# A change to a kernel

A Trainium2 kernel in Tile. Each change is traced through the code before it is run; then its result is given, and at the end why.

## The inputs

From the reference program:

~~~python
D_MODEL = 1024
BATCH = 1
SEQ = 1024
DEPTH = 1
PLE_DIM = 256
POOL_GROUPS = 4
POOL_WIDTH = D_MODEL // 2
POOL_GROUP_DIM = POOL_WIDTH // POOL_GROUPS
POOL_WINDOWS = (2, 4, 8, 16)
MAX_WINDOW = 16
LRU_WIDTH = D_MODEL
LRU_HEADS = 8
LRU_HEAD_DIM = LRU_WIDTH // LRU_HEADS
CONV_WIDTH = 4
LRU_C = 8.0
N_BRANCHES = 2
D_FF = ((8 * D_MODEL // 3 + 255) // 256) * 256
RMS_EPS = 1e-6
IN_COLS = POOL_WIDTH + 2 * LRU_WIDTH + N_BRANCHES * D_MODEL
kernel_name = "hybrid_pool_rglru_gated_block"
_drawn_inputs = setup_inputs
def setup_inputs(seed: int = 0) -> dict:
    key = jax.random.key(seed)
    ks = jax.random.split(key, 32)
    f32 = jnp.float32
    nrm = lambda k, shape, fan_in: jax.random.normal(k, shape, f32) * (fan_in ** -0.5)
    gain = lambda k, shape: 1.0 + 0.02 * jax.random.normal(k, shape, f32)
    small = lambda k, shape: 0.02 * jax.random.normal(k, shape, f32)
    u = jax.random.uniform(ks[14], (DEPTH, LRU_WIDTH), f32, 0.9, 0.999)
    s = u ** (1.0 / LRU_C)
    lru_lambda = jnp.log(s) - jnp.log1p(-s)
    return {
        "x": jax.random.normal(ks[0], (BATCH, SEQ, D_MODEL), f32),
        "p": jax.random.normal(ks[1], (DEPTH, BATCH, SEQ, PLE_DIM), f32),
        "norm1_g": gain(ks[2], (DEPTH, D_MODEL)),
        "w_in": nrm(ks[3], (DEPTH, D_MODEL, IN_COLS), D_MODEL),
        "b_gate": small(ks[4], (DEPTH, N_BRANCHES, D_MODEL)),
        "pool_w": nrm(ks[5], (DEPTH, POOL_GROUPS, POOL_GROUP_DIM, POOL_GROUP_DIM), POOL_GROUP_DIM),
        "pool_scale": 1.0 + 0.1 * jax.random.normal(ks[6], (DEPTH, POOL_WIDTH), f32),
        "pool_proj": nrm(ks[7], (DEPTH, POOL_WIDTH, D_MODEL), POOL_WIDTH),
        "conv_w": nrm(ks[8], (DEPTH, CONV_WIDTH, LRU_WIDTH), CONV_WIDTH),
        "conv_b": small(ks[9], (DEPTH, LRU_WIDTH)),
        "w_rg": nrm(ks[10], (DEPTH, LRU_HEADS, LRU_HEAD_DIM, LRU_HEAD_DIM), LRU_HEAD_DIM),
        "b_rg": small(ks[11], (DEPTH, LRU_HEADS, LRU_HEAD_DIM)),
        "w_ig": nrm(ks[12], (DEPTH, LRU_HEADS, LRU_HEAD_DIM, LRU_HEAD_DIM), LRU_HEAD_DIM),
        "b_ig": small(ks[13], (DEPTH, LRU_HEADS, LRU_HEAD_DIM)),
        "lru_lambda": lru_lambda,
        "lru_proj": nrm(ks[15], (DEPTH, LRU_WIDTH, D_MODEL), LRU_WIDTH),
        "w_out": nrm(ks[16], (DEPTH, D_MODEL, D_MODEL), D_MODEL),
        "norm2_g": gain(ks[17], (DEPTH, D_MODEL)),
        "w_ffn_in": nrm(ks[18], (DEPTH, D_MODEL, 2 * D_FF), D_MODEL),
        "w_ffn_out": nrm(ks[19], (DEPTH, D_FF, D_MODEL), D_FF),
        "ple_norm_g": gain(ks[20], (DEPTH, D_MODEL)),
        "w_ple_gate": nrm(ks[21], (DEPTH, D_MODEL, D_MODEL), D_MODEL),
        "w_ple_proj": nrm(ks[22], (DEPTH, PLE_DIM, D_MODEL), PLE_DIM),
        "final_g": gain(ks[23], (D_MODEL,)),
    }
def setup_inputs(seed=0):
    import zlib
    import numpy as np
    out = dict(_drawn_inputs(seed))
    spreads = {}
    factors = {'norm1_g': 5.045,
     'b_gate': 8.0,
     'b_rg': 8.0,
     'b_ig': 8.0,
     'norm2_g': 4.582,
     'ple_norm_g': 8.0,
     'final_g': 2.904}
    for name, (base, spread) in spreads.items():
        noise = np.random.default_rng([zlib.crc32(name.encode()), seed]).standard_normal(out[name].shape)
        drawn = base * np.exp(spread * noise) if base else spread * noise
        out[name] = __import__('jax').numpy.asarray(drawn.astype(out[name].dtype))
    for name, factor in factors.items():
        out[name] = (out[name] * factor).astype(out[name].dtype)
    return out
~~~

## The kernel

This version passes the check below.

~~~python
from contextlib import ExitStack
import concourse.bass as bass
import concourse.tile as tile
from concourse import mybir
from concourse._compat import with_exitstack
F32 = mybir.dt.float32
F32R = mybir.dt.float32r
AF = mybir.ActivationFunctionType
ALU = mybir.AluOpType
ET = mybir.EngineType
P = 128
D = 1024
T = 1024
H = 512
KD = D // P
DFF = 2816
NJ = DFF // P
PLE = 256
KP = PLE // P
NG = 4
NH = 8
EPS = 1e-6
LRU_C = 8.0
WSLOT = KD * P
FF_BLOCKS = ((0, 6), (6, 12), (12, 17), (17, 22))
C_G1, C_BG, C_PS, C_CW, C_CB, C_BR, C_BI, C_LAM, C_G2, C_G3, C_GF = (
    0, 8, 24, 28, 60, 68, 76, 84, 92, 100, 108)
NCONST = 116
@with_exitstack
def hybrid_block(ctx: ExitStack, tc: tile.TileContext, xT, pT, vec, w_in, w_rgig, w_pool,
                 w_pproj, w_lru, w_out, w_fin, w_fout, w_pg, w_pp, outT):
    nc = tc.nc
    act, dve, pool, pe = nc.scalar, nc.vector, nc.gpsimd, nc.tensor
    cp = ctx.enter_context(tc.tile_pool(name="cp", bufs=1))
    wp = ctx.enter_context(tc.tile_pool(name="wp", bufs=1))
    ap_ = ctx.enter_context(tc.tile_pool(name="ap", bufs=1))
    pp = ctx.enter_context(tc.tile_pool(name="pp", bufs=4, space=bass.MemoryType.PSUM))
    ctx.enter_context(tc.manual_schedule(engines={ET.PE, ET.SP}))
    NA = 42
    def at(name, dt=F32):
        return ap_.tile([P, T], dt, name=name, tag="a", bufs=NA)
    def ps():
        return pp.tile([P, T], F32, name="ps", tag="ps")
    cv = cp.tile([P, NCONST], F32, name="cv")
    nc.sync.dma_start(cv, vec)
    ones = cp.tile([P, P], F32, name="ones")
    pool.memset(ones, 1.0 / D)
    epsc = cp.tile([P, 1], F32, name="epsc")
    pool.memset(epsc, EPS)
    icnt = cp.tile([P, 16], F32, name="icnt")
    for t in range(16):
        pool.memset(icnt[:, t:t + 1], 1.0 / (t + 1))
    def col(base, i):
        return cv[:, base + i:base + i + 1]
    def split_l(dst, x, h):
        dve.tensor_tensor(dst, x, h.bitcast(F32), ALU.subtract)
    def split(x, name):
        h = at(name + "h", F32R)
        lo = at(name + "l", F32R)
        act.copy(h, x)
        split_l(lo, x, h)
        return h, lo
    def split_scaled(x, scale, name):
        h = at(name + "h", F32R)
        lo = at(name + "l", F32R)
        act.activation(h, x, AF.Copy, scale=scale)
        dve.scalar_tensor_tensor(lo, x, scale, h.bitcast(F32), ALU.mult, ALU.subtract)
        return h, lo
    order = []
    ready = {}
    state = {"next": 0}
    def load_next():
        key, src, kk = order[state["next"]]
        state["next"] += 1
        raw = wp.tile([P, WSLOT], F32, name="wr", tag="wr", bufs=2)
        wh = wp.tile([P, WSLOT], F32R, name="wh", tag="wh", bufs=3)
        wl = wp.tile([P, WSLOT], F32R, name="wl", tag="wl", bufs=3)
        n = kk * P
        nc.sync.dma_start(raw[:, :n], src)
        act.copy(wh[:, :n], raw[:, :n])
        split_l(wl[:, :n], raw[:, :n], wh[:, :n])
        ready[key] = (wh, wl)
    def weights(key):
        while key not in ready:
            load_next()
        ahead = 2
        idx = next(i for i, o in enumerate(order) if o[0] == key)
        while state["next"] < len(order) and state["next"] <= idx + ahead:
            load_next()
        return ready.pop(key)
    def mm(out, w, xs, k0=0, wcol=None):
        wh, wl = w
        n = len(xs)
        for k, (xh, xl) in enumerate(xs):
            c = (k0 + k) * P
            a, b = wh[:, c:c + P], wl[:, c:c + P]
            for wt, xt, first, last in ((a, xh, k == 0, False), (a, xl, False, False),
                                        (b, xh, False, k == n - 1)):
                for s in (0, H):
                    pe.matmul(out[:, s:s + H], wt, xt[:, s:s + H], start=first, stop=last)
    def add_square(x, ss, first, name):
        if first:
            act.activation(ss, x, AF.Square)
        else:
            sq = at("sq" + name)
            act.activation(sq, x, AF.Square)
            dve.tensor_add(ss, ss, sq)
    def rstd_of(ss, name):
        m = ps()
        for s in (0, H):
            pe.matmul(m[:, s:s + H], ones, ss[:, s:s + H], start=True, stop=True)
        r = at("r" + name)
        t = at("rt" + name)
        act.activation(t, m, AF.Sqrt, bias=epsc)
        dve.reciprocal(r, t)
        dve.tensor_mul(t, r, r)
        dve.scalar_tensor_tensor(t, m, EPS, t, ALU.add, ALU.mult)
        dve.tensor_scalar(t, t, -0.5, 1.5, ALU.mult, ALU.add)
        dve.tensor_mul(r, r, t)
        return r
    ZP, ZL, ZG, ZS = 0, 4, 12, 20
    order += [(("in", ZL + c), w_in[ZL + c], KD) for c in (0, 1)]
    for c in range(NH):
        order.append((("in", ZG + c), w_in[ZG + c], KD))
        if c + 2 < NH:
            order.append((("in", ZL + c + 2), w_in[ZL + c + 2], KD))
        order.append((("rgig", c), w_rgig[c], 2))
    order += [(("in", ZS + 8), w_in[ZS + 8], KD), (("in", ZS + 9), w_in[ZS + 9], KD)]
    for m in range(KD):
        order.append((("lru", m), w_lru[m], KD))
        if m + 2 < KD:
            order.append((("in", ZS + 8 + m + 2), w_in[ZS + 8 + m + 2], KD))
    order += [(("in", ZP + g), w_in[ZP + g], KD) for g in range(NG)]
    order += [(("in", ZS), w_in[ZS], KD), (("pool", 0), w_pool, NG), (("in", ZS + 1), w_in[ZS + 1], KD)]
    for m in range(KD):
        order.append((("pproj", m), w_pproj[m], NG))
        if m + 2 < KD:
            order.append((("in", ZS + m + 2), w_in[ZS + m + 2], KD))
    order += [(("out", m), w_out[m], KD) for m in range(KD)]
    ff_seq = []
    for b, (j0, j1) in enumerate(FF_BLOCKS):
        for j in range(j0, j1):
            if not (b > 0 and j == j0):
                ff_seq.append(("g", j))
            ff_seq.append(("u", j))
        if b + 1 < len(FF_BLOCKS):
            ff_seq.append(("g", j1))
        ff_seq += [("o", b, m) for m in range(KD)]
    for it in ff_seq:
        if it[0] == "g":
            order.append((it, w_fin[it[1]], KD))
        elif it[0] == "u":
            order.append((it, w_fin[NJ + it[1]], KD))
        else:
            j0, j1 = FF_BLOCKS[it[1]]
            order.append((it, w_fout[it[2], :, j0 * P:j1 * P], j1 - j0))
    for m in range(KD):
        order += [(("pp", m), w_pp[m], KP), (("pg", m), w_pg[m], KD)]
    ss = at("ss1")
    xs = []
    for k in range(KD):
        xk = at("x")
        nc.sync.dma_start(xk, xT[k])
        if k == 0:
            load_next()
            load_next()
        xs.append(split_scaled(xk, col(C_G1, k), "xg"))
        add_square(xk, ss, k == 0, "1")
    lam = cv[:, C_LAM:C_LAM + NH]
    sc = cp.tile([P, 8, NH], F32, name="sc")
    e_, d_, s_, s2, acc, mx, nsp, psp = (sc[:, i, :] for i in range(8))
    act.activation(e_, lam, AF.Abs)
    act.activation(e_, e_, AF.Exp, scale=-1.0)
    dve.tensor_scalar(d_, e_, 2.0, None, ALU.add)
    dve.reciprocal(d_, d_)
    dve.tensor_mul(s_, e_, d_)
    dve.tensor_mul(s2, s_, s_)
    dve.tensor_scalar(acc, s2, 1.0 / 17, 1.0 / 15, ALU.mult, ALU.add)
    for q in (13, 11, 9, 7, 5, 3, 1):
        dve.tensor_mul(acc, acc, s2)
        dve.tensor_scalar(acc, acc, 1.0 / q, None, ALU.add)
    dve.tensor_mul(acc, acc, s_)
    dve.tensor_scalar(mx, lam, -1.0, 0.0, ALU.mult, ALU.max)
    dve.scalar_tensor_tensor(acc, acc, 2.0, mx, ALU.mult, ALU.add)
    dve.tensor_scalar(nsp, acc, -LRU_C, None, ALU.mult)
    dve.tensor_scalar(psp, acc, LRU_C, None, ALU.mult)
    def z_of(key):
        z = ps()
        mm(z, weights(key), xs)
        return z
    zl_ps = {}
    w01 = [weights(("in", ZL + c)) for c in (0, 1)]
    for c in (0, 1):
        zl_ps[c] = ps()
    for k in range(KD):
        xh, xl = xs[k]
        for c in (0, 1):
            wh, wl = w01[c]
            a, b = wh[:, k * P:(k + 1) * P], wl[:, k * P:(k + 1) * P]
            for wt, xt, first, last in ((a, xh, k == 0, False), (a, xl, False, False),
                                        (b, xh, False, k == KD - 1)):
                for s in (0, H):
                    pe.matmul(zl_ps[c][:, s:s + H], wt, xt[:, s:s + H], start=first, stop=last)
    rstd1 = rstd_of(ss, "1")
    def conv(c):
        z = at("zl")
        dve.tensor_mul(z, zl_ps.pop(c), rstd1)
        xc = at("xc")
        dve.tensor_scalar(xc, z, col(C_CW, 3 * NH + c), col(C_CB, c), ALU.mult, ALU.add)
        for j in (2, 1, 0):
            d = 3 - j
            dve.scalar_tensor_tensor(xc[:, d:], z[:, :T - d], col(C_CW, j * NH + c), xc[:, d:],
                                     ALU.mult, ALU.add)
        return xc, split(xc, "xc")
    ys = []
    xcs = {}
    for c in range(NH):
        xcs[c] = conv(c) if c < 2 and c not in xcs else xcs[c]
        zg = z_of(("in", ZG + c))
        gl = at("gl")
        dve.tensor_mul(gl, zg, rstd1)
        act.activation(gl, gl, AF.Gelu_apprx_tanh)
        if c + 2 < NH:
            zl_ps[c + 2] = z_of(("in", ZL + c + 2))
        xc, xcp = xcs.pop(c)
        w = weights(("rgig", c))
        pr, pi = ps(), ps()
        mm(pr, w, [xcp], 0)
        mm(pi, w, [xcp], 1)
        if c + 1 < NH and c + 1 not in xcs:
            xcs[c + 1] = conv(c + 1)
        r = at("r")
        ig = at("ig")
        act.activation(r, pr, AF.Sigmoid, bias=col(C_BR, c))
        act.activation(ig, pi, AF.Sigmoid, bias=col(C_BI, c))
        th = at("th")
        act.activation(th, r, AF.Tanh, scale=psp[:, c:c + 1])
        act.activation(r, r, AF.Exp, scale=nsp[:, c:c + 1])
        q = at("q")
        act.activation(q, r, AF.Square)
        dve.scalar_tensor_tensor(th, q, 1.0, th, ALU.add, ALU.mult)
        dve.tensor_scalar(th, th, 0.0, None, ALU.max)
        act.activation(th, th, AF.Sqrt)
        pool.memset(th[:, 0:1], 1.0)
        dve.tensor_mul(ig, ig, xc)
        dve.tensor_mul(ig, ig, th)
        h = at("h")
        dve.tensor_tensor_scan(h, r, ig, 0.0, ALU.mult, ALU.add)
        dve.tensor_mul(gl, gl, h)
        ys.append(split(gl, "y"))
    def gate(i):
        z = z_of(("in", ZS + i))
        g = at("g")
        dve.tensor_mul(g, z, rstd1)
        act.activation(g, g, AF.Sigmoid, bias=col(C_BG, i))
        return g
    g1 = {m: gate(8 + m) for m in (0, 1)}
    t1 = []
    for m in range(KD):
        y = ps()
        mm(y, weights(("lru", m)), ys)
        g = g1.pop(m)
        dve.tensor_mul(g, g, y)
        t1.append(g)
        if m + 2 < KD:
            g1[m + 2] = gate(8 + m + 2)
    mixed = []
    pooled = []
    for gi in range(NG):
        w = 2 << gi
        zp_ps = z_of(("in", ZP + gi))
        z = at("zp")
        dve.tensor_mul(z, zp_ps, rstd1)
        cur = z
        for i in range(gi + 1):
            d = 1 << i
            nxt = at("ws")
            pool.tensor_copy(nxt[:, :d], cur[:, :d])
            dve.tensor_add(nxt[:, d:], cur[:, d:], cur[:, :T - d])
            cur = nxt
        dve.tensor_mul(cur[:, :w], cur[:, :w], icnt[:, :w])
        dve.tensor_sub(cur[:, :w], cur[:, :w], z[:, :w])
        dve.scalar_tensor_tensor(cur[:, w:], cur[:, w:], 1.0 / w, z[:, w:], ALU.mult, ALU.subtract)
        pooled.append(split(cur, "pl"))
    g0 = {0: gate(0)}
    wpl = weights(("pool", 0))
    g0[1] = gate(1)
    for gi in range(NG):
        mx_ps = ps()
        mm(mx_ps, wpl, [pooled[gi]], gi)
        mixed.append(split_scaled(mx_ps, col(C_PS, gi), "mx"))
    ms = []
    for m in range(KD):
        y = ps()
        mm(y, weights(("pproj", m)), mixed)
        g = g0.pop(m)
        dve.tensor_mul(g, g, y)
        dve.tensor_add(g, g, t1[m])
        ms.append(split(g, "m"))
        if m + 2 < KD:
            g0[m + 2] = gate(m + 2)
    hs, vs = [], []
    ss2 = at("ss2")
    for m in range(KD):
        o = ps()
        w = weights(("out", m))
        xk = at("xr")
        nc.sync.dma_start(xk, xT[m])
        mm(o, w, ms)
        dve.tensor_add(xk, xk, o)
        hs.append(xk)
        vs.append(split_scaled(xk, col(C_G2, m), "v"))
        add_square(xk, ss2, m == 0, "2")
    rstd2 = None
    fs, sg = {}, {}
    ss3 = None
    v2 = []
    for it in ff_seq:
        o = ps()
        if it[0] in "gu":
            mm(o, weights(it), vs)
            if rstd2 is None:
                rstd2 = rstd_of(ss2, "2")
            j = it[1]
            a = at("ff")
            dve.tensor_mul(a, o, rstd2)
            if it[0] == "g":
                act.activation(a, a, AF.Silu)
                sg[j] = a
            else:
                dve.tensor_mul(a, a, sg.pop(j))
                fs[j] = split(a, "f")
        else:
            _, b, m = it
            j0, j1 = FF_BLOCKS[b]
            mm(o, weights(it), [fs[j] for j in range(j0, j1)])
            dve.tensor_add(hs[m], hs[m], o)
            if b == len(FF_BLOCKS) - 1:
                v2.append(split_scaled(hs[m], col(C_G3, m), "v2"))
                if m == 0:
                    ss3 = at("ss3")
                add_square(hs[m], ss3, m == 0, "3")
    pls = []
    for k in range(KP):
        pk = at("pk")
        nc.sync.dma_start(pk, pT[k])
        pls.append(split(pk, "p"))
    ss4 = at("ss4")
    rstd3 = None
    for m in range(KD):
        e = ps()
        mm(e, weights(("pp", m)), pls)
        z = ps()
        mm(z, weights(("pg", m)), v2)
        if rstd3 is None:
            rstd3 = rstd_of(ss3, "3")
        g = at("pg")
        dve.tensor_mul(g, z, rstd3)
        act.activation(g, g, AF.Sigmoid)
        dve.tensor_mul(g, g, e)
        dve.tensor_add(hs[m], hs[m], g)
        add_square(hs[m], ss4, m == 0, "4")
    rstd4 = rstd_of(ss4, "4")
    for m in range(KD):
        dve.scalar_tensor_tensor(hs[m], hs[m], col(C_GF, m), rstd4, ALU.mult, ALU.mult)
        nc.sync.dma_start(outT[m], hs[m])
def kernel(**inputs):
    import numpy as np
    import concourse.bacc as bacc
    from concourse.bass_utils import run_bass_kernel_spmd
    a = {k: np.asarray(v) for k, v in inputs.items()}
    def cols(v):
        return v.reshape(-1, P).T
    def tiles(w):
        k, m = w.shape
        return np.ascontiguousarray(
            w.reshape(k // P, P, m // P, P).transpose(2, 1, 0, 3)).reshape(m // P, P, k)
    vec = np.concatenate([
        cols(a["norm1_g"][0]), cols(a["b_gate"][0].reshape(-1)), cols(a["pool_scale"][0]),
        cols(a["conv_w"][0].reshape(-1)), cols(a["conv_b"][0]), cols(a["b_rg"][0].reshape(-1)),
        cols(a["b_ig"][0].reshape(-1)), cols(a["lru_lambda"][0]), cols(a["norm2_g"][0]),
        cols(a["ple_norm_g"][0]), cols(a["final_g"])], axis=1)
    arrays = {
        "xT": a["x"][0].T.reshape(KD, P, T),
        "pT": a["p"][0, 0].T.reshape(KP, P, T),
        "vec": vec,
        "w_in": tiles(a["w_in"][0]),
        "w_rgig": np.concatenate([a["w_rg"][0], a["w_ig"][0]], axis=2),
        "w_pool": a["pool_w"][0].transpose(1, 0, 2).reshape(P, NG * P),
        "w_pproj": tiles(a["pool_proj"][0]),
        "w_lru": tiles(a["lru_proj"][0]),
        "w_out": tiles(a["w_out"][0]),
        "w_fin": tiles(a["w_ffn_in"][0]),
        "w_fout": tiles(a["w_ffn_out"][0]),
        "w_pg": tiles(a["w_ple_gate"][0]),
        "w_pp": tiles(a["w_ple_proj"][0]),
    }
    arrays = {k: np.ascontiguousarray(v) for k, v in arrays.items()}
    nc = bacc.Bacc("TRN2", target_bir_lowering=False, num_devices=1)
    args = [nc.dram_tensor(k, v.shape, F32, kind="ExternalInput").ap() for k, v in arrays.items()]
    args.append(nc.dram_tensor("outT", (KD, P, T), F32, kind="ExternalOutput").ap())
    with tile.TileContext(nc) as tc:
        hybrid_block(tc, *args)
    r = run_bass_kernel_spmd(nc, [arrays], core_ids=[0])
    got = np.asarray(r.results[0]["outT"])
    return np.ascontiguousarray(got.reshape(D, T).T).reshape(1, T, D)
~~~

## The check

Each version is built for the chip and then run in the instruction-level simulator with its race detector on. The run must end, and the outputs must be finite and agree with the reference within bounds. A version can fail by a data race, a semaphore race, a deadlock, NaN or inf, wrong values, a read of memory that it has not written, or a refusal by the build. The simulator fills memory that was never written with NaN and refuses most reads of bytes that still belong to an earlier tile. Tile gives a tile its slot at its first write; tiles of one tag take their slots in the order in which the code first writes them, while other ready work may be reordered; a deadlock over slots is found when the kernel is built.

## Change 1, to the kernel above

~~~diff
--- before.py
+++ after.py
@@ -22,6 +22,8 @@
 EPS = 1e-6
 LRU_C = 8.0
 WSLOT = KD * P
+NHOLD = 4
+SPLIT = 512
 FF_BLOCKS = ((0, 6), (6, 12), (12, 17), (17, 22))
 C_G1, C_BG, C_PS, C_CW, C_CB, C_BR, C_BI, C_LAM, C_G2, C_G3, C_GF = (
     0, 8, 24, 28, 60, 68, 76, 84, 92, 100, 108)
@@ -35,18 +37,22 @@
     wp = ctx.enter_context(tc.tile_pool(name="wp", bufs=1))
     ap_ = ctx.enter_context(tc.tile_pool(name="ap", bufs=1))
     pp = ctx.enter_context(tc.tile_pool(name="pp", bufs=4, space=bass.MemoryType.PSUM))
-    ctx.enter_context(tc.manual_schedule(engines={ET.PE, ET.SP}))
-    NA = 42
+    ctx.enter_context(tc.manual_schedule(engines={ET.PE, ET.SP, ET.DVE, ET.Activation, ET.Pool}))
+    NA = 43
     def at(name, dt=F32):
         return ap_.tile([P, T], dt, name=name, tag="a", bufs=NA)
     def ps():
         return pp.tile([P, T], F32, name="ps", tag="ps")
     cv = cp.tile([P, NCONST], F32, name="cv")
-    nc.sync.dma_start(cv, vec)
+    act.dma_start(cv, vec)
+    mean = cp.tile([P, 1], F32, name="mean")
+    pool.memset(mean, 1.0 / D)
     ones = cp.tile([P, P], F32, name="ones")
-    pool.memset(ones, 1.0 / D)
-    epsc = cp.tile([P, 1], F32, name="epsc")
-    pool.memset(epsc, EPS)
+    pool.memset(ones, 1.0)
+    ident = cp.tile([P, P], F32, name="ident")
+    pool.memset(ident, 1.0)
+    pool.affine_select(ident, ident, pattern=[[-1, P]], compare_op=ALU.is_equal, fill=0.0, base=0,
+                       channel_multiplier=1)
     icnt = cp.tile([P, 16], F32, name="icnt")
     for t in range(16):
         pool.memset(icnt[:, t:t + 1], 1.0 / (t + 1))
@@ -66,19 +72,33 @@
         act.activation(h, x, AF.Copy, scale=scale)
         dve.scalar_tensor_tensor(lo, x, scale, h.bitcast(F32), ALU.mult, ALU.subtract)
         return h, lo
+    held = {("pg", m): None for m in range(KD - NHOLD, KD)}
+    held.update({("pp", m): "pp" for m in range(KD - NHOLD, KD)})
+    packs = {}
     order = []
     ready = {}
     state = {"next": 0}
     def load_next():
         key, src, kk = order[state["next"]]
         state["next"] += 1
+        n = kk * P
         raw = wp.tile([P, WSLOT], F32, name="wr", tag="wr", bufs=2)
-        wh = wp.tile([P, WSLOT], F32R, name="wh", tag="wh", bufs=3)
-        wl = wp.tile([P, WSLOT], F32R, name="wl", tag="wl", bufs=3)
-        n = kk * P
-        nc.sync.dma_start(raw[:, :n], src)
-        act.copy(wh[:, :n], raw[:, :n])
-        split_l(wl[:, :n], raw[:, :n], wh[:, :n])
+        if key in held:
+            if held[key] is None or held[key] not in packs:
+                packs[held[key]] = at("hwh", F32R), at("hwl", F32R)
+            wh, wl = packs[held[key]]
+            if held[key] is not None:
+                o = key[1] % NHOLD * n
+                wh, wl = wh[:, o:o + n], wl[:, o:o + n]
+        else:
+            wh = wp.tile([P, WSLOT], F32R, name="wh", tag="wh", bufs=3)
+            wl = wp.tile([P, WSLOT], F32R, name="wl", tag="wl", bufs=3)
+        c = n // 2 if state["next"] <= 2 else n
+        for a in range(0, n, c):
+            (act if c < n else nc.sync).dma_start(raw[:, a:a + c], src[:, a:a + c])
+        for a in range(0, n, c):
+            act.copy(wh[:, a:a + c], raw[:, a:a + c])
+            split_l(wl[:, a:a + c], raw[:, a:a + c], wh[:, a:a + c])
         ready[key] = (wh, wl)
     def weights(key):
         while key not in ready:
@@ -88,16 +108,19 @@
         while state["next"] < len(order) and state["next"] <= idx + ahead:
             load_next()
         return ready.pop(key)
-    def mm(out, w, xs, k0=0, wcol=None):
+    def mm(out, w, xs, k0=0, t0=0, t1=T, hook=None):
         wh, wl = w
         n = len(xs)
         for k, (xh, xl) in enumerate(xs):
+            if hook is not None and k == hook[0]:
+                hook[1]()
             c = (k0 + k) * P
             a, b = wh[:, c:c + P], wl[:, c:c + P]
             for wt, xt, first, last in ((a, xh, k == 0, False), (a, xl, False, False),
                                         (b, xh, False, k == n - 1)):
-                for s in (0, H):
-                    pe.matmul(out[:, s:s + H], wt, xt[:, s:s + H], start=first, stop=last)
+                for s in range(t0, t1, H):
+                    e = min(s + H, t1)
+                    pe.matmul(out[:, s - t0:e - t0], wt, xt[:, s:e], start=first, stop=last)
     def add_square(x, ss, first, name):
         if first:
             act.activation(ss, x, AF.Square)
@@ -105,19 +128,37 @@
             sq = at("sq" + name)
             act.activation(sq, x, AF.Square)
             dve.tensor_add(ss, ss, sq)
-    def rstd_of(ss, name):
-        m = ps()
-        for s in (0, H):
-            pe.matmul(m[:, s:s + H], ones, ss[:, s:s + H], start=True, stop=True)
-        r = at("r" + name)
-        t = at("rt" + name)
-        act.activation(t, m, AF.Sqrt, bias=epsc)
-        dve.reciprocal(r, t)
-        dve.tensor_mul(t, r, r)
-        dve.scalar_tensor_tensor(t, m, EPS, t, ALU.add, ALU.mult)
-        dve.tensor_scalar(t, t, -0.5, 1.5, ALU.mult, ALU.add)
-        dve.tensor_mul(r, r, t)
-        return r
+    class Rstd:
+        def __init__(self, ss, t0=0, t1=T):
+            self.ss, self.t0, self.t1, self.n = ss, t0, t1, (t1 - t0) // P
+        def sums(self):
+            n = self.n
+            self.ps = m = ps()
+            for i in range(n):
+                t = self.t0 + i * P
+                pe.matmul(m[:, i:i + 1], self.ss[:, t:t + P], mean, start=True, stop=True)
+            sm = cp.tile([P, 3, 8], F32, name="sm", tag="sm", bufs=2)
+            v, r, t = (sm[:, i, :n] for i in range(3))
+            dve.tensor_scalar(v, m[:, :n], EPS, None, ALU.add)
+            act.activation(t, v, AF.Sqrt)
+            dve.reciprocal(r, t)
+            dve.tensor_mul(t, r, r)
+            dve.tensor_mul(t, t, v)
+            dve.tensor_scalar(t, t, -0.5, 1.5, ALU.mult, ALU.add)
+            dve.tensor_mul(r, r, t)
+            self.diag = at("diag")
+            dve.tensor_tensor(
+                self.diag[:, :n * P].rearrange("p (n x) -> p n x", n=n),
+                ident.rearrange("p (o x) -> p o x", o=1).broadcast_to([P, n, P]),
+                r.rearrange("p (n o) -> p n o", o=1).broadcast_to([P, n, P]), ALU.mult)
+        def spread(self):
+            n = self.n * P
+            rep = at("rstd")
+            for c in range(0, n, H):
+                e = min(c + H, n)
+                pe.matmul(self.ps[:, c:e], ones, self.diag[:, c:e], start=True, stop=True)
+            act.copy(rep[:, self.t0:self.t1], self.ps[:, :n])
+            return rep
     ZP, ZL, ZG, ZS = 0, 4, 12, 20
     order += [(("in", ZL + c), w_in[ZL + c], KD) for c in (0, 1)]
     for c in range(NH):
@@ -155,17 +196,21 @@
             j0, j1 = FF_BLOCKS[it[1]]
             order.append((it, w_fout[it[2], :, j0 * P:j1 * P], j1 - j0))
     for m in range(KD):
-        order += [(("pp", m), w_pp[m], KP), (("pg", m), w_pg[m], KD)]
+        order += [(("pg", m), w_pg[m], KD), (("pp", m), w_pp[m], KP)]
     ss = at("ss1")
     xs = []
+    xks = []
     for k in range(KD):
         xk = at("x")
         nc.sync.dma_start(xk, xT[k])
-        if k == 0:
-            load_next()
-            load_next()
-        xs.append(split_scaled(xk, col(C_G1, k), "xg"))
-        add_square(xk, ss, k == 0, "1")
+        xks.append(xk)
+    load_next()
+    load_next()
+    for k in range(KD):
+        xs.append(split_scaled(xks[k], col(C_G1, k), "xg"))
+        if k > 0:
+            add_square(xks[k - 1], ss, k == 1, "1")
+    add_square(xks[KD - 1], ss, False, "1")
     lam = cv[:, C_LAM:C_LAM + NH]
     sc = cp.tile([P, 8, NH], F32, name="sc")
     e_, d_, s_, s2, acc, mx, nsp, psp = (sc[:, i, :] for i in range(8))
@@ -201,60 +246,110 @@
                                         (b, xh, False, k == KD - 1)):
                 for s in (0, H):
                     pe.matmul(zl_ps[c][:, s:s + H], wt, xt[:, s:s + H], start=first, stop=last)
-    rstd1 = rstd_of(ss, "1")
-    def conv(c):
+    def conv_first(c):
         z = at("zl")
         dve.tensor_mul(z, zl_ps.pop(c), rstd1)
         xc = at("xc")
-        dve.tensor_scalar(xc, z, col(C_CW, 3 * NH + c), col(C_CB, c), ALU.mult, ALU.add)
+        act.activation(xc, z, AF.Identity, scale=col(C_CW, 3 * NH + c), bias=col(C_CB, c))
+        return z, xc
+    def conv_taps(c, z, xc):
         for j in (2, 1, 0):
             d = 3 - j
             dve.scalar_tensor_tensor(xc[:, d:], z[:, :T - d], col(C_CW, j * NH + c), xc[:, d:],
                                      ALU.mult, ALU.add)
-        return xc, split(xc, "xc")
+    def gates(c, pr, pi):
+        r, ig, th, q = at("r"), at("ig"), at("th"), at("q")
+        act.activation(r, pr, AF.Sigmoid, bias=col(C_BR, c))
+        act.activation(ig, pi, AF.Sigmoid, bias=col(C_BI, c))
+        act.activation(th, r, AF.Tanh, scale=psp[:, c:c + 1])
+        act.activation(r, r, AF.Exp, scale=nsp[:, c:c + 1])
+        act.activation(q, r, AF.Square)
+        return r, ig, th, q
     ys = []
+    gls = {}
     xcs = {}
+    chain = None
+    def slot_a(c, product):
+        nonlocal chain
+        nxt = c + 1 if c + 1 < NH else None
+        if nxt is not None:
+            z, xcn = conv_first(nxt)
+        if chain is not None:
+            r, ig, th, q = gates(c - 1, *chain)
+            xc = xcs.pop(c - 1)[0]
+        if nxt is not None:
+            conv_taps(nxt, z, xcn)
+        if chain is not None:
+            dve.tensor_mul(ig, ig, xc)
+            dve.scalar_tensor_tensor(th, q, 1.0, th, ALU.add, ALU.mult)
+            dve.tensor_scalar(th, th, 0.0, None, ALU.max)
+            chain = (r, ig, th)
+        if nxt is not None:
+            xcs[nxt] = (xcn, split(xcn, "xc"))
+        product()
+    def slot_b(c, product, evacuate):
+        nonlocal chain
+        if chain is not None:
+            r, ig, th = chain
+            act.activation(th, th, AF.Sqrt)
+            pool.memset(th[:, 0:1], 1.0)
+            dve.tensor_mul(ig, ig, th)
+            dve.tensor_tensor_scan(ig, r, ig, 0.0, ALU.mult, ALU.add)
+        product()
+        evacuate()
+        if chain is not None:
+            gl = gls.pop(c - 1)
+            dve.tensor_mul(gl, gl, ig)
+            ys.append(split(gl, "y"))
+            chain = None
+    def gelu(c, z):
+        gl = at("gl")
+        dve.tensor_mul(gl, z, rstd1)
+        act.activation(gl, gl, AF.Gelu_apprx_tanh)
+        gls[c] = gl
+    norm1 = Rstd(ss)
+    rstd1 = None
     for c in range(NH):
-        xcs[c] = conv(c) if c < 2 and c not in xcs else xcs[c]
-        zg = z_of(("in", ZG + c))
-        gl = at("gl")
-        dve.tensor_mul(gl, zg, rstd1)
-        act.activation(gl, gl, AF.Gelu_apprx_tanh)
-        if c + 2 < NH:
-            zl_ps[c + 2] = z_of(("in", ZL + c + 2))
-        xc, xcp = xcs.pop(c)
+        hold = {}
+        def product_a(c=c, hold=hold):
+            hold["z"] = z_of(("in", ZG + c))
+        def product_b(c=c):
+            if c + 2 < NH:
+                zl_ps[c + 2] = z_of(("in", ZL + c + 2))
+        if c == 0:
+            z0 = ps()
+            mm(z0, weights(("in", ZG)), xs, hook=(1, norm1.sums))
+            rstd1 = norm1.spread()
+            z, xc0 = conv_first(0)
+            conv_taps(0, z, xc0)
+            xcs[0] = (xc0, split(xc0, "xc"))
+            hold["z"] = z0
+            z, xc1 = conv_first(1)
+            product_b()
+            conv_taps(1, z, xc1)
+            xcs[1] = (xc1, split(xc1, "xc"))
+            gelu(0, z0)
+        else:
+            slot_a(c, product_a)
+            slot_b(c, product_b, lambda: gelu(c, hold["z"]))
         w = weights(("rgig", c))
         pr, pi = ps(), ps()
-        mm(pr, w, [xcp], 0)
-        mm(pi, w, [xcp], 1)
-        if c + 1 < NH and c + 1 not in xcs:
-            xcs[c + 1] = conv(c + 1)
-        r = at("r")
-        ig = at("ig")
-        act.activation(r, pr, AF.Sigmoid, bias=col(C_BR, c))
-        act.activation(ig, pi, AF.Sigmoid, bias=col(C_BI, c))
-        th = at("th")
-        act.activation(th, r, AF.Tanh, scale=psp[:, c:c + 1])
-        act.activation(r, r, AF.Exp, scale=nsp[:, c:c + 1])
-        q = at("q")
-        act.activation(q, r, AF.Square)
-        dve.scalar_tensor_tensor(th, q, 1.0, th, ALU.add, ALU.mult)
-        dve.tensor_scalar(th, th, 0.0, None, ALU.max)
-        act.activation(th, th, AF.Sqrt)
-        pool.memset(th[:, 0:1], 1.0)
-        dve.tensor_mul(ig, ig, xc)
-        dve.tensor_mul(ig, ig, th)
-        h = at("h")
-        dve.tensor_tensor_scan(h, r, ig, 0.0, ALU.mult, ALU.add)
-        dve.tensor_mul(gl, gl, h)
-        ys.append(split(gl, "y"))
+        mm(pr, w, [xcs[c][1]], 0)
+        mm(pi, w, [xcs[c][1]], 1)
+        chain = (pr, pi)
     def gate(i):
         z = z_of(("in", ZS + i))
         g = at("g")
         dve.tensor_mul(g, z, rstd1)
         act.activation(g, g, AF.Sigmoid, bias=col(C_BG, i))
         return g
-    g1 = {m: gate(8 + m) for m in (0, 1)}
+    g1 = {}
+    def gate_of(m):
+        def product():
+            g1[m] = gate(8 + m)
+        return product
+    slot_a(NH, gate_of(0))
+    slot_b(NH, gate_of(1), lambda: None)
     t1 = []
     for m in range(KD):
         y = ps()
@@ -315,12 +410,21 @@
     fs, sg = {}, {}
     ss3 = None
     v2 = []
+    pls = []
     for it in ff_seq:
+        if it == ("o", len(FF_BLOCKS) - 2, 0):
+            for k in range(KP):
+                pk = at("pk")
+                nc.sync.dma_start(pk, pT[k])
+                pls.append(split(pk, "p"))
         o = ps()
         if it[0] in "gu":
-            mm(o, weights(it), vs)
             if rstd2 is None:
-                rstd2 = rstd_of(ss2, "2")
+                norm2 = Rstd(ss2)
+                mm(o, weights(it), vs, hook=(4, norm2.sums))
+                rstd2 = norm2.spread()
+            else:
+                mm(o, weights(it), vs)
             j = it[1]
             a = at("ff")
             dve.tensor_mul(a, o, rstd2)
@@ -340,30 +444,51 @@
                 if m == 0:
                     ss3 = at("ss3")
                 add_square(hs[m], ss3, m == 0, "3")
-    pls = []
-    for k in range(KP):
-        pk = at("pk")
-        nc.sync.dma_start(pk, pT[k])
-        pls.append(split(pk, "p"))
     ss4 = at("ss4")
+    norm3 = Rstd(ss3)
     rstd3 = None
-    for m in range(KD):
+    wple = {}
+    def ple(m, t0, t1, hook=None):
+        nonlocal rstd3
+        n = t1 - t0
+        if m not in wple:
+            wple[m] = weights(("pg", m)), weights(("pp", m))
+        wg, we = wple[m]
+        z = ps()
+        mm(z, wg, v2, 0, t0, t1, hook)
+        if rstd3 is None:
+            rstd3 = norm3.spread()
         e = ps()
-        mm(e, weights(("pp", m)), pls)
-        z = ps()
-        mm(z, weights(("pg", m)), v2)
-        if rstd3 is None:
-            rstd3 = rstd_of(ss3, "3")
-        g = at("pg")
-        dve.tensor_mul(g, z, rstd3)
+        mm(e, we, pls, 0, t0, t1)
+        g = at("pg")[:, :n]
+        hm = hs[m][:, t0:t1]
+        dve.tensor_mul(g, z[:, :n], rstd3[:, t0:t1])
         act.activation(g, g, AF.Sigmoid)
-        dve.tensor_mul(g, g, e)
-        dve.tensor_add(hs[m], hs[m], g)
-        add_square(hs[m], ss4, m == 0, "4")
-    rstd4 = rstd_of(ss4, "4")
-    for m in range(KD):
-        dve.scalar_tensor_tensor(hs[m], hs[m], col(C_GF, m), rstd4, ALU.mult, ALU.mult)
-        nc.sync.dma_start(outT[m], hs[m])
+        dve.tensor_mul(g, g, e[:, :n])
+        dve.tensor_add(hm, hm, g)
+        if m == 0:
+            act.activation(ss4[:, t0:t1], hm, AF.Square)
+        else:
+            sq = at("sq4")[:, :n]
+            act.activation(sq, hm, AF.Square)
+            dve.tensor_add(ss4[:, t0:t1], ss4[:, t0:t1], sq)
+    def finish(norm, t0, t1):
+        rstd4 = norm.spread()
+        for m in range(KD):
+            hm = hs[m][:, t0:t1]
+            dve.scalar_tensor_tensor(hm, hm, col(C_GF, m), rstd4[:, t0:t1], ALU.mult, ALU.mult)
+            nc.sync.dma_start(outT[m, :, t0:t1], hm)
+    for m in range(KD - NHOLD):
+        ple(m, 0, T, (4, norm3.sums) if m == 0 else None)
+    for m in range(KD - NHOLD, KD):
+        ple(m, 0, SPLIT)
+    first, second = Rstd(ss4, 0, SPLIT), Rstd(ss4, SPLIT, T)
+    for m in range(KD - NHOLD, KD):
+        ple(m, SPLIT, T, (5, first.sums) if m == KD - NHOLD else None)
+        if m == KD - NHOLD + 1:
+            finish(first, 0, SPLIT)
+    second.sums()
+    finish(second, SPLIT, T)
 def kernel(**inputs):
     import numpy as np
     import concourse.bacc as bacc
~~~

### Trace

**1. Inventory, in diff order.**
- Constants: `NHOLD`, `SPLIT` are new.
- Scheduling: all compute engines are now manual. `NA` goes 42 to 43.
- Constant tiles: `cv` loads from the ACT queue; `mean` and `ident` are new, `ones` is 1.0, `epsc` is gone.
- `load_next`: held weights go to tag "a"; the first two loads are split in halves on the ACT queue.
- `mm`: column range and hook.
- `Rstd`: sums per token, a diagonal, a spread; tag "sm" has 2 bufs.
- Order: "pg" before "pp"; all x DMAs come first.
- RG-LRU loop: `slot_a`/`slot_b`, in-place scan.
- FFN: `pls` is loaded earlier and norm2 is hooked.
- PLE: halves of columns, two final norms.

**2. SBUF bytes per partition.** Tag "a": 43*4096 = 176128. `wp`: (2+3+3)*4096 = 32768. `cp`, rounded up to 32 bytes: 480 (`cv`) + 32 + 512 + 512 + 64 + 256 (`sc`) + 2*96 (`sm`) = 2048. The total is 210944, against the roughly 208 KiB (212992) that the Trainium skill's SBUF page leaves after descriptor scratch. About 2048 bytes remain, so it fits if no other reservation is large.

**3. Is the norm arithmetic right?** `pe.matmul(m[:, i:i + 1], self.ss[:, t:t + P], mean, ...)` gives token p of block i its mean on partition p. `affine_select` keeps ident where p - x == 0. `diag[p, n, x]` is ident times r[p, n], and `ones` transposed times diag gives r[x, n] on every partition. Here v = mean + EPS, and t becomes 1.5 - 0.5*r*r*v, as before. The values agree.

**4. Do the eight one-column matmuls damage each other?** Each has `start=True`. The Trainium skill's PSUM page says that this clears bits over the bank and not data. None accumulates later, so the earlier columns survive. The open group of `z0` lies in another tile, hence in other banks (two banks per tile). `spread` overwrites m only after diag, which derives from the DVE read of m.

**5. PSUM slots, 4.** At c=0: zl0, zl1, z0 and the norm tile make 4. The fifth, zl_ps[2], needs a release: `act.copy(rep...)` and `conv_first(0)` precede it. At c=1: zl2, pr0, pi0 are live (3); `conv_first(2)` and `gates(0, ...)` read them before `product_a`. Slot_b adds zl3 beside z1; gelu frees z1 before pr, pi. c=7 and `slot_a(NH, ...)` need fewer. In PLE: z, the norm tile and e make 3.

**6. Names in the new loop.** c=0 sets xcs[0] and xcs[1]. `slot_a(1)` pops zl_ps[2] and xcs[0] and makes xcs[2]; rgig1 uses xcs[1]. At c=7 `nxt` is None. `slot_a(NH)` pops xcs[7], and `slot_b(NH)` pops gls[7]. The gl of c-1 exists, since gelu(c-1) ran one iteration before. The scan writes ig over its own same-position input, and `th[:, 0:1]` is set after Sqrt. `ys` ends with 8 pairs.

**7. Could fixed order deadlock on wh/wl, 3 slots?** Where two weights are fetched before a product, a fourth load is issued early.
- w01: ZL0, ZL1, ZG0 fill the slots; the copy of ZL2 waits for ZL0. The PE product needs only xs and the split ZL0/ZL1, all earlier on ACT and DVE. It proceeds.
- gate(1): pool0, ZS+1, pproj0 are live, and ZS+2 waits for ZS+1. That product needs xs and a PSUM slot freed by an earlier DVE multiply.
- ple(0): pg0, pp0, pg1 are live, and pp1 waits for pg0. The z product contains `norm3.sums`, whose PE part needs ss3, finished earlier on DVE. The DVE and ACT parts of sums stand behind the load, but z does not wait for them; only `spread` does, after z on PE. There is no cycle.
- ple(1), ple(2): the fourth load waits for pg1, then pg2, likewise. pg2 waits for pp0, whose product e0 needs the spread; the sums' Sqrt is issued on ACT before pg2's copy. From ple(3) the loads are held.

**8. Tag "a", 43 slots, at first writes in code order.**
- Start: 8 x + 16 xs + ss + sq = 26.
- c=6: xs 16, rstd 1, ys 10, gl 1, xc5 1, xc6 group 3, z and xc7 2, gates 4 = 38. c=7: 38.
- t1 loop: 16+1+16+8 = 41.
- Pool stage: about 37.
- ms at m=5: xs and rstd 17, t1[6..7] 2, mixed 8, g 2, ms 12 = 41.
- Output product: at most 39.
- FFN block 2 with pls: hs 8, vs 16, rstd 1, fs 10, sg 1, pls 4, pk 1 = 41. Block 3 at j=21: 38.
- PLE base: hs 8, pls 4, v2 16, rstd3, ss4 = 30. ple(3) adds pg4 and the pp pack (34); ple(6) has pg4..pg7 and the pack, 40; g and sq make 42.
- Second halves: diag makes 41; pg4 goes after its z product, so g and sq reach 41 again.

The peak is 42 of 43, and every release counted comes from code before the write. This suspicion closes too.

**9. Held weight slices.** "pp": n = 256, `key[1] % NHOLD * n` gives 0, 256, 512, 768 for m = 4..7, ending at 1024. packs[None] is renewed per pg, while `ready` keeps the old pair. Each is written wholly before use.

**10. Column halves.** `out[:, s - t0:e - t0]` with t0=512 writes z[:, 0:512], and `z[:, :n]` reads the same. ss4 is fully written by ple(0), then added to. First sums read 0:512 after all m did that half. The rstd tile is written and read on the same half. `finish(first)` touches hs[:, 0:512]; remaining ple calls touch 512:1024. Second sums follow the last add.

**11. Operand rules.** ACT DMAs are HWDGE and plain. GpSimd touches only SBUF. Identity takes [P,1] scale and bias. The diag multiply has SBUF inputs at partition 0. `sm` has 5 uses over 2 slots, each dead before the second next. The exact builder rules for `affine_select` and `broadcast_to` are not printed.

**12. Weighing.** No fault was found. The riskiest access is the fourth weight load in `ple(0)` under fixed ACT order; it closes because `mm(z, wg, v2, 0, t0, t1, hook)` waits on nothing behind that load. Next are the 42 of 43 slots at ple(6) and the SBUF margin. The version is expected to pass.

Verdict before the run: it passes the check (chance of passing: 88 in 100).

### Result

The version passed the check.

## Why change 1 passed

A near version deadlocked:

~~~text
DeadlockException: Deadlock detected!
Tile wh_8584 (needed by I-8587, InstTensorCopy from kernel.py::93) is waiting for a slot of tag 'wh' (without tag= or offset=, a tile's tag is its name) of pool 'wp' (bufs=3); all of that tag's slots are held by wh_8398, wh_8480, wh_8532.
If the tiles on a line above must be live at the same time, raise bufs= for their tag or give some of them another tag.
  line 520, in kernel: with tile.TileContext(nc) as tc:
~~~

From that version to this one:

~~~diff
--- before.py
+++ after.py
@@ -73,5 +73,7 @@
         dve.scalar_tensor_tensor(lo, x, scale, h.bitcast(F32), ALU.mult, ALU.subtract)
         return h, lo
-    held = {("pg", m) for m in range(KD - NHOLD, KD)}
+    held = {("pg", m): None for m in range(KD - NHOLD, KD)}
+    held.update({("pp", m): "pp" for m in range(KD - NHOLD, KD)})
+    packs = {}
     order = []
     ready = {}
@@ -83,5 +85,10 @@
         raw = wp.tile([P, WSLOT], F32, name="wr", tag="wr", bufs=2)
         if key in held:
-            wh, wl = at("hwh", F32R), at("hwl", F32R)
+            if held[key] is None or held[key] not in packs:
+                packs[held[key]] = at("hwh", F32R), at("hwl", F32R)
+            wh, wl = packs[held[key]]
+            if held[key] is not None:
+                o = key[1] % NHOLD * n
+                wh, wl = wh[:, o:o + n], wl[:, o:o + n]
         else:
             wh = wp.tile([P, WSLOT], F32R, name="wh", tag="wh", bufs=3)
~~~

The tightest place is `wple`. Weights for m = 4..7 are read in the `ple(m, 0, SPLIT)` loop and again in the `ple(m, SPLIT, T)` loop, so four "pp" pairs are live together while `wh` and `wl` have `bufs=3`.

In the near version `held` named only "pg", so "pp" weights took `wh` slots. The message shows a copy waiting for tag 'wh', with all slots held by wh_8398, wh_8480 and wh_8532. These are likely pp4, pp5 and pp6, and wh_8584 likely pp7. The slot of pp4 frees only after its second-half product, which PE issues after `ple(7, 0, SPLIT)`, and that call needs pp7: a cycle.

`held.update({("pp", m): "pp" ...})` removes it. The four weights share one pair of tag "a" tiles at offsets 0, 256, 512 and 768, with n = 256. This costs 2 slots: the base of 30, four "pg" pairs and the pack make 40 of `NA = 43`, which leaves room for `g` or `sq`.

The old kernel fetched and used each "pp" weight once per m, so three slots sufficed. The slot rule comes from the code's `bufs=3` and the message.

On a chip. No chip run of this version is shown, and a pass in the simulator leaves that open.

The trace in hindsight. The forecast was right. Steps 7 to 9 decided it: "From ple(3) the loads are held", the pack counted in tag "a", and slices ending at 1024. They never state that four "pp" pairs live across both halves would exceed three `wh` slots, and step 12 ranks `ple(0)` as riskiest instead.

Step 8 is false in "g and sq make 42" and "The peak is 42 of 43". `dve.tensor_add(hm, hm, g)`, the last read of `g`, must finish before `sq` is written from `hm`, so ple(6) reaches 41 and the peak is 41. Its "g and sq reach 41 again" is 40. Step 12 repeats the 42. The start count of 26 in step 8 is also too high: each x tile but the last is released by its square one step after its split, so with all 16 `xs` tiles live only two x tiles remain, and the count is 20.

Step 11 left the builder's rules for `affine_select` and `broadcast_to` open; the build accepted both. The SBUF total also fitted.

To carry over. When a loop over column halves reuses cached weights, count all weight tiles live from the first half to their last read in the second half, per tag, against `bufs`. Then add any tiles moved to another tag to that tag's own peak.
